# A change to a kernel

A Trainium2 kernel in raw Bass. Each change is traced through the code before it is run; then its result is given, and at the end why.

## The inputs

From the reference program:

~~~python
D_MODEL = 1024
BATCH = 1
SEQ = 256
DEPTH = 2
N_HEADS = 16
HEAD_DIM = D_MODEL // N_HEADS
N_KV_HEADS = 4
GROUP = N_HEADS // N_KV_HEADS
ROT_DIM = HEAD_DIM // 4
ROPE_THETA = 500000.0
WINDOW = 128
BLOCK = 128
CONV_WIDTH = D_MODEL
CONV_K = 3
D_FF = -(-8 * D_MODEL // (3 * 256)) * 256
Q_W = N_HEADS * HEAD_DIM
KV_W = N_KV_HEADS * HEAD_DIM
IN_COLS = Q_W + 2 * KV_W + 3 * CONV_WIDTH + 2 * D_MODEL
RMS_EPS = 1e-6
NEG_INF = -1e30
CHUNK = 64
N_A_LAYERS = DEPTH // 2
N_B_LAYERS = DEPTH - N_A_LAYERS
EPS = 1e-6
MA_HEADS = 8
MA_QK = 64
MA_V = D_MODEL // MA_HEADS
MA_CONV = 4
MA_QK_COLS = 2 * MA_HEADS * MA_QK
MA_PROJ = MA_QK_COLS + 2 * D_MODEL + 2 * MA_HEADS
SB_HEADS = 16
SB_DIM = D_MODEL // SB_HEADS
SB_BLOCK = 128
PEER_HEADS = 8
PEER_NKEYS = 128
PEER_EXPERTS = PEER_NKEYS * PEER_NKEYS
PEER_QDIM = 256
PEER_TOPK = 16
PEER_BLOCK = 128
_drawn_inputs = setup_inputs
def setup_inputs(seed=0):
    out = dict(first_inputs(seed))
    for name, value in second_inputs(seed + 1).items():
        if name != "x":
            out[name + "_2"] = value
    return out
def setup_inputs(seed=0):
    import zlib
    import numpy as np
    out = dict(_drawn_inputs(seed))
    spreads = {}
    factors = {'attn_sink': 8.0,
     'ada_b_2': 8.0,
     'norm_mix_g_2': 8.0,
     'norm_ffn_g_2': 8.0,
     'ma_hnorm_g_2': 8.0,
     'kv_ada_b_2': 8.0,
     'kv_norm_g_2': 8.0,
     'k_norm_g_2': 8.0,
     'sb_q_norm_g_2': 8.0}
    for name, (base, spread) in spreads.items():
        noise = np.random.default_rng([zlib.crc32(name.encode()), seed]).standard_normal(out[name].shape)
        drawn = base * np.exp(spread * noise) if base else spread * noise
        out[name] = __import__('jax').numpy.asarray(drawn.astype(out[name].dtype))
    for name, factor in factors.items():
        out[name] = (out[name] * factor).astype(out[name].dtype)
    return out
~~~

## The kernel

This version passes the check below. Parts that the changes do not touch are left out, as marked.

~~~python
import math
from contextlib import ExitStack
import numpy as np
import concourse.bass as bass
from concourse import mybir
F32 = mybir.dt.float32
F32R = mybir.dt.float32r
I32 = mybir.dt.int32
U32 = mybir.dt.uint32
ALU = mybir.AluOpType
ACT = mybir.ActivationFunctionType
AX = mybir.AxisListType
# ... lines 13 to 23 left out
WINDOW = 128
D_FF = 2816
FC = D_FF // P
EPS = 1e-6
NEG = -1e30
R, B = 3, 4
COLS = 512
SLOTS_A = 36
Q_S, KV_S, CB_S, CC_S, CX_S, GA_S, GB_S = 0, 2, 3, 5, 7, 9, 11
CONVP_S, ATTNP_S, OUT_S, FFN_S, DOWN_S = 13, 15, 17, 19, 30
Q0, KV0, CB0, CC0, CX0, GA0, GB0 = 0, 1024, 1536, 2560, 3584, 4608, 5632
DOWN_PIECES = [(0, 8), (8, 8), (16, 6)]
HALVES = 2 * SLOTS_A
HI, LEAD = 4, 3
FFN_H, DOWN_H = 2 * FFN_S, 2 * DOWN_S
ROWS_BY = [[(t, half) for t in range(NT) for half in range(2)], [(t, half) for half in range(2) for t in range(NT)]]
ROOTS = "abs_reciprocal_sqrt_and_small"
D_UNITS = 4 + 4 + 4 + 4 + 4 + FC - NT
A_UNITS = 4 + 2 + 4 + 6 + 4 + 4 + 4 + 4 + 1
TAIL = 4
G_PRE, G_FFN, CONVW = 0, KC, 2 * KC
NCOL = 2 * KC + 3 * KC
LSTM_HEADS, LSTM_QK, LSTM_V, LSTM_CONV = 8, 64, 128, 4
AHEAD = 4
WARM = {"begin": 14, "ffn input": 4, "lstm input": 11, "rotated columns": 7, "lstm gates": 5, "lstm output": 5}
PIECES_IN_HEADS = {0: (4, 0), 1: (4, 1), 2: (6, 0), 4: (6, 1)}
ROWS_IN_HEADS = {3: (0, 0), 5: (0, 1), 6: (1, 0), 7: (1, 1)}
GATE_ROWS = (2, 5, 11)
LATE_ROWS = ((2, 11), (0, 8))
SB_HEADS, SB_DIM = 16, 64
PEER_HEADS, NKEYS, TOPK = 8, 128, 16
EXPERTS = NKEYS * NKEYS
PAIR_BLOCKS, PAIRS = [(0, 0, 4, 16), (64, 4, 16, 4)], 112
assert all(j < 16 if i < 4 else j < 4 for i in range(TOPK) for j in range(TOPK) if (i + 1) * (j + 1) <= TOPK)
ADA_CHUNKS = 2 * 6 * KC + 2 * KC
ADA_LAYER = ADA_CHUNKS // DEPTH
KV_ADA = 2 * 6 * KC
PICKS = PEER_HEADS * TOPK
RING = 8
HALF_RING = RING // 2
EIGHT, PLACES = (0, 1, 2, 3, 8, 9, 4, 5), 10
EIGHTS = 4 * EIGHT
TEN = (6, 7) + EIGHT
ROW = [EIGHTS[q] if q < len(EIGHTS) else TEN[(q - len(EIGHTS)) % PLACES] for q in range(DEPTH * NT * PICKS)]
EARLIER = [[p for p in range(max(0, q - PLACES), q) if ROW[p] == ROW[q]][-1:] for q in range(len(ROW))]
TURN = [ROW[:q + 1].count(ROW[q]) for q in range(len(ROW))]
PART = 2
LAST = DEPTH * NT * PICKS - 1
PAIRED = LAST + 1 - PART
DIAGS = 16
HALF_TILE = P // 2
SIDES_FIRST = [(0,), (1, 2), (3,), (4, 5), (6, 7)]
SIDES_LATER = [(0, 1), (2, 3), (4, 5), (6, 7)]
CHOSEN = [[e * TOPK + k for es in (SIDES_LATER if tt else SIDES_FIRST) for k in range(TOPK) for e in es] for tt in range(DEPTH * NT)]
SIDE = [c // TOPK % 2 for tile in CHOSEN for c in tile]
FIRST_OF_SIDE = [tt * PICKS + SIDE[tt * PICKS:(tt + 1) * PICKS].index(s) for tt in range(DEPTH * NT) for s in range(2)]
LAST_OF_SIDE = [(tt + 1) * PICKS - 1 - SIDE[tt * PICKS:(tt + 1) * PICKS][::-1].index(s) for tt in range(DEPTH * NT) for s in range(2)]
CORE = 4
CHOICES = [[(0, 0, 1), (0, 1, 4), (0, 4, 8)], [(0, 0, 8)], [(1, 0, 4), (1, 4, 8)], [(1, 0, 4), (1, 4, 8)]]
CHOICES_BEFORE = [0, 3, 4, 6, 8]
def counted(first, steps):
    out = []
    for name, n in steps:
        first += n
        out.append((name, first))
    return dict(out)
QUERIES_BY = ((0, 0), (0, 1), (1, 0), (0, 2), (0, 3), (1, 2), (1, 1), (1, 3))
KEYS_BEFORE = (1, 2, 4, 8)
CHOICE_WORK = (6, 6, 8, 8, 8, 8, 6, 6, 8, 8, 5, 5, 5, 5, 6, 6, 6, 6, 5, 5, 6, 6, 3, 9, 9, 9, 9, 9, 9, 2)
SECOND_BEST = 21
def choice(name, n, calls=1, quiet=0):
    whole, done, out = calls * sum(CHOICE_WORK) - quiet, -quiet, []
    for i, w in enumerate(calls * CHOICE_WORK):
        out.append(((name, i), n * max(0, done + w) // whole - n * max(0, done) // whole))
        done += w
    return out
def groups_of(t):
    return [(("core", i), CORE) for i in range(len(STICK_GROUPS[t]) + 2)]
def plan_of(t):
    out, q, step = ((3, 3, 41), (2, 2, 20))[t]
# ... lines 104 to 111 stand in the diff
N_MIX, N_FFN, N_KV, LCONV = 0, 2 * KC, 4 * KC, 5 * KC
NCOL2 = 5 * KC + LSTM_CONV * KC
PEER_A_UNITS = 8 + 8 + 8 + 2
LSTM_A_UNITS = 6 + 4 + LSTM_HEADS + 4
TILE_A_UNITS = 10 + 2 + 2 + 4 + 4 + 4
A_BANKS = DEPTH * A_UNITS + 4 + LSTM_HEADS + 4
SLOTS_L, SLOTS_B, R2, SLOTS_T = 8, 12, 2, 12
STICK_GROUPS = [[[h + p + 2 * i for i in range(4)] for h in (0, 8) for p in range(2)],
                [[h + p + 2 * i for i in range(2)] for h in (0, 4, 8, 12) for p in range(2)]]
STICK_BEFORE = [0, len(STICK_GROUPS[0])]
PLAN = [counted(0, choice("part", 13, 1, sum(CHOICE_WORK) // 4) + [("between", 5)] + choice("rest", 25) + [("late", 1)] + choice("choose", 44)),
        plan_of(0), plan_of(1), counted(0, [("first", 2)] + choice("late", 40))]
assert max(max(p.values()) for p in PLAN) <= PICKS
BEGINS = [[min(p for p in range(PICKS) if h0 <= CHOSEN[tt][p] // TOPK < h1) for _, h0, h1 in CHOICES[tt]] for tt in range(DEPTH * NT)]
STICK_FULL = [DEPTH * A_UNITS + LSTM_A_UNITS + PEER_A_UNITS + TILE_A_UNITS * t + 11 for t in range(NT)]
def build(nc, ins, out):
    ctx = ExitStack()
    with ctx:
        def sem(name):
            return ctx.enter_context(nc.semaphore(name))
        def psum(name):
            return ctx.enter_context(nc.psum_tensor(name, [P, 512], F32))
        def sb(name, shape, dt=F32, stack=ctx):
            return stack.enter_context(nc.sbuf_tensor(name, shape, dt))
        def twice(name, shape, stack=ctx):
            with ExitStack() as once:
                plain = sb(name, shape, F32, once)
            return plain, sb(name + "_r", shape, F32R, stack)
        ident = sb("ident", [P, P])
        halves = sb("halves", [P, HALF_TILE])
        x = sb("x", [P, NT, D])
        normed = ExitStack()
        xn = sb("xn", [P, NT, D], F32, normed)
        normed.close()
        flo_b = sb("flo_b", [P, KC, SEQ], F32R)
        hT, hT_r = twice("hT", [P, KC, SEQ])
        wring, wring_r = twice("wring", [P, B, KC, COLS])
        adac = sb("adac", [P, ADA_CHUNKS])
        adal = sb("adal", [P, ADA_LAYER])
        cols2 = sb("cols2", [P, NCOL2])
        adab = sb("adab", [P, ADA_CHUNKS])
        rsb = sb("rsb", [P, 32])
        modA = sb("modA", [P, 5, KC])
        cols = sb("cols", [P, NCOL])
        ssx = sb("ssx", [P, NT])
        rsx = sb("rsx", [P, NT])
        ssm = sb("ssm", [P, NT, 2])
        rsm = sb("rsm", [P, NT])
        ms = sb("ms", [P, NT])
        junk = sb("junk", [P, D])
        rsv, rsa = sb("rsv", [P, 32]), sb("rsa", [P, 32])
        first = ExitStack()
        def sa(name, shape, dt=F32):
            return sb(name, shape, dt, first)
        post_gain = sa("rows", [P, 2, D])
        crow = sa("crow", [P, D])
        aring = sa("aring", [P, 2, D])
        mask8 = sa("mask8", [P, NT, SEQ])
        cs = sa("cs", [P, 2, NT, HALF])
        sinks = sa("sinks", [P, HEADS])
        silu = sa("silu", [P, 2, SEQ])
        att = ExitStack()
        def st(name, shape, dt=F32):
            return sb(name, shape, dt, att)
        cbT, cbT_r = twice("cbT", [P, KC, SEQ], att)
        ccT, ccT_r = twice("ccT", [P, KC, SEQ], att)
        sga = ccT
        uT, uT_r = twice("uT", [P, KC, SEQ + 2], att)
        cvt = st("cvt", [P, 2, SEQ])
        zrow = st("zrow", [P, NT, Q0 + CB0])
        roped = ExitStack()
        rt = sb("rt", [P, 4, NT * (HEADS + KV_HEADS) * HALF], F32, roped)
        kdup = sb("kdup", [P, NT, KV_HEADS, 2, HD], F32, roped)
        roped.close()
        S = st("S", [P, 2, NT, SEQ])
        PR = st("PR", [P, 2, NT, SEQ])
        PT = st("PT", [P, 2, NT, SEQ])
        qT, qT_r = twice("qT", [P, KC, SEQ], att)
        kT = st("kT", [P, KV_HEADS, SEQ])
        nm = st("nm", [P, HEADS, NT])
        rmx = st("rmx", [P, HEADS, NT])
        den = st("den", [P, HEADS, NT])
        es = st("es", [P, 4, NT])
        rden = st("rden", [P, NT, 4])
        sgb = st("sgb", [P, KC, SEQ])
        wtop = st("wtop", [P, HI // 2, KC // 2, COLS], F32R)
        att.close()
        fhi = sa("fhi", [P, FC, SEQ], F32R)
        hhi = sa("hhi", [P, KC, SEQ], F32R)
        hlo_raw, hlo = twice("hlo", [P, KC, SEQ], first)
        x_scaled = hlo_raw[:, :, :].rearrange("p k s -> p (k s)").rearrange("p (t d) -> p t d", t=NT)
        flo_a = sa("flo_a", [P, FC - KC, SEQ], F32R)
        first.close()
        def upper_of(n):
# ... lines 206 to 274 left out
        after = sk("after", [P, P])
# ... lines 276 to 385 left out
        def _(sp):
# ... lines 387 to 462 left out
        def _(pe):
# ... lines 464 to 544 left out
            for l in range(DEPTH):
# ... lines 546 to 727 left out
                def first_upper(t, n):
                    upper_split(n)
                    pe.wait_ge(hT_ready, 8 * l + 4 + 2 * t + n % 2 + 1)
                    w_hi, _ = weights_of(n)
# ... lines 732 to 735 left out
                def first_lower(t, n):
                    split(n)
                    _, w_lo = weights_of(n)
# ... lines 739 to 771 left out
                                banks.append(bank_d())
                            m = split_products(banks[c], n, c)
                            if n % 2:
                                m.then_inc(pd_full, 1)
                        half_done(n)
                split_row_outputs()
                assert (nd[0], na[0]) == ((l + 1) * D_UNITS + 2, (l + 1) * A_UNITS)
            def split(m):
                pe.wait_ge(wlo_ready, DEPTH * HALVES + m + 1)
            def tile_columns(bank, full, src):
                for half in range(2):
                    b = bank()
                    for i in range(4):
                        c = 4 * half + i
                        m = nc.tensor.transpose(b[:, i * P:(i + 1) * P], src[:, c * P:(c + 1) * P], ident[:, :])
                    m.then_inc(full, 1)
            def gate_row_half(c0, half):
                b = bank_a()
                for i in range(4):
                    c = c0 + 4 * half + i
                    m = nc.tensor.matmul(b[:, i * P:(i + 1) * P], adac[:, c:c + 1].to_broadcast([P, P]), ident[:, :],
                                         start=True, stop=True)
                m.then_inc(pa_full, 1)
            def gate_row(c0):
                for half in range(2):
                    gate_row_half(c0, half)
            def experts_first():
                def columns_of_tile(t):
                    pe.wait_ge(txn_ready, t + 1)
                    tile_columns(bank_d, pd_full, xn[:, t])
                def queries(t, j, after_column=lambda c: None):
                    m = SLOTS_L + j
                    if t == 0:
                        pe.wait_ge(w_in_slot[place_of(m)], landed_b(m))
                    b = bank_a()
                    for c in range(4):
                        for k in range(KC):
                            i = mm(b[:, c * P:(c + 1) * P], place(m)[:, k, c * P:(c + 1) * P], hT[:, k, t * P:(t + 1) * P],
                                   k == 0, k == KC - 1)
                        if c == 3:
                            i.then_inc(pa_full, 1)
                            owed[0] += t
                            settle()
                        after_column(c)
                def keys(t, q4):
                    pe.wait_ge(qp_ready, QUERIES_BY.index((t, q4)) + 1)
                    key_bank(lambda hp, cut: qp[t][:, hp, cut], q4)
                def out_rows(b, t, m):
                    if t == 0:
                        split(m)
                    i = rows_product(b, m, tile_of(y_hi, t), tile_of(y_lo, t),
                                     lambda k: k % 4 == 0 and pe.wait_ge(yT_ready, 2 * t + k // 4 + 1))
                    if t:
                        half_done(m)
                        if m % 2:
                            i.then_inc(late_rows, 1)
                    elif m % 2:
                        i.then_inc(pd_full, 1)
                def divided_queries(t, j):
                    queries(t, j, lambda c: weighted(0, EARLY_COLUMNS[t, j][c], False))
                b = bank_d()
                out_rows(b, 0, 12)
                out_rows(b, 0, 13)
                b = bank_d()
                out_rows(b, 0, 14)
                y_columns(1)
                out_rows(b, 0, 15)
                out_rows(pr[2], 1, 12)
                out_rows(pr[2], 1, 13)
                columns_of_tile(0)
                out_rows(pr[3], 1, 14)
                out_rows(pr[3], 1, 15)
                settle()
                pe.wait_ge(thT_ready, 1)
                queries(0, 0)
                columns_of_tile(1)
                pe.wait_ge(experts_in, 32)
                keys(0, 0)
                queries(0, 1)
                rows_back(0)
# ... lines 852 to 870 stand in the diff
                    cut = slice(t * P + s * HALF_TILE, t * P + (s + 1) * HALF_TILE)
                    for half in range(2):
                        b = bank_a()
                        for i in range(4):
                            for a in range(2):
                                m = nc.tensor.matmul(b[a * HALF_TILE:(a + 1) * HALF_TILE, i * P:(i + 1) * P], hT[:, 4 * half + i, cut], ident[:, :],
                                                     start=True, stop=True)
                        m.then_inc(pa_full, 1)
            def key_bank(q, q4):
                b = bank_a()
                for i in range(4):
                    s, half = i // 2, i % 2
                    cut = slice(s * HALF_TILE, (s + 1) * HALF_TILE)
                    for a in range(2):
                        m = nc.tensor.matmul(b[a * HALF_TILE:(a + 1) * HALF_TILE, i * P:(i + 1) * P], q(4 * q4 + 2 * a + half, cut),
                                             keysT[:, half, :], start=True, stop=True)
                m.then_inc(pa_full, 1)
            def key_scores(q):
                for q4 in range(4):
                    key_bank(q, q4)
            idle_products(WARM["lstm input"])
            for t in range(NT):
                for j in range(2):
                    b = bank_a()
                    for m in (2 * j, 2 * j + 1):
                        if t == 0:
                            pe.wait_ge(whi_ready, DEPTH * HALVES + m + 1)
                            if m == 2:
                                norm_transposes(DEPTH, 0, 1, bank_d, pd_full)
                        arrived = (lambda k: None) if m else lambda k, t=t: k % 4 == 0 and pe.wait_ge(hT_ready, 8 * DEPTH + 2 * t + k // 4 + 1)
                        lower_there = (lambda m=m: split(m)) if t == 0 else lambda: None
                        i = rows_product_late(b, m, tile_of(x_hi, t), tile_of(x_lo, t), arrived, lower_there)
                        if t:
                            half_done(m)
                    i.then_inc(pa_full, 1)
            for m in range(4, 8):
                split(m)
                b = bank_d()
                for c in range(2):
                    i = columns_product(b, m, c, seq_of(x_hi), seq_of(x_lo))
                i.then_inc(pd_full, 1)
                half_done(m)
            pe.wait_ge(wg_ready, 1)
            for g in range(2):
                for k in range(KC):
                    for q, (w, h) in enumerate(((wg_hi, x_hi), (wg_hi, x_lo), (wg_lo, x_hi))):
                        m = mm(pr[0][0:LSTM_HEADS, g * SEQ:(g + 1) * SEQ], w[:, k, g * LSTM_HEADS:(g + 1) * LSTM_HEADS], seq_of(h)(k),
                               k == 0 and q == 0, k == KC - 1 and q == 2)
            m.then_inc(if_full, 1)
            gate_bank = []
            def gate_piece(p, part=None):
                m, t = 8 + p // 2, p % NT
                if part != 1:
                    if t == 0:
                        split(m)
                    if m % 2 == 0:
                        gate_bank.append(bank_d())
                ks = range(KC) if part is None else range(part * (KC // 2), (part + 1) * (KC // 2))
                i = rows_product(gate_bank[p // 4 * NT + t], m, tile_of(x_hi, t), tile_of(x_lo, t), ks=ks)
                if part == 0:
                    return
                if m % 2:
                    i.then_inc(pd_full, 1)
                if t:
                    half_done(m)
            for p in range(AHEAD):
                gate_piece(p)
            settle()
            pe.wait_ge(if_exp, 1)
            for i in range(4):
                src = (gg, gm)[i // 2]
                m = nc.tensor.transpose(pr[1][:, i * LSTM_HEADS:(i + 1) * LSTM_HEADS], src[:, (i % 2) * P:(i % 2 + 1) * P],
                                        ident[0:LSTM_HEADS, 0:LSTM_HEADS])
            m.then_inc(gcol_full, 1)
            idle_products_in(pr[3], WARM["lstm gates"])
            pe.wait_ge(gcol_ready, 1)
            pe.wait_ge(qk_silu, KC // 2)
            pe.wait_ge(v_ready, 1)
            def lstm_scores(h):
                b0 = (h % 2) * LSTM_QK
# ... lines 951 to 990 left out
            def weighted(tt, k, late=True):
                until = tt * PICKS + (multiplied(k) if late else k)
                while multiplied_rows[0] < until:
                    q = multiplied_rows[0]
                    both = q + 1 < min(until, PAIRED) and SIDE[q] != SIDE[q + 1]
                    multiplied_rows[0] += 2 if both else 1
                    if q % PICKS == 0 and tt:
                        pe.wait_ge(sums_read, tt)
                    pe.wait_ge(diag_ready, multiplied_rows[0])
                    for half in range(2):
                        for p in range(q, multiplied_rows[0]):
                            side = slice(SIDE[p] * HALF_TILE, (SIDE[p] + 1) * HALF_TILE)
                            m = nc.tensor.matmul(pr[half][side, :], diag[:, p % DIAGS, :], row(p)[:, D + half * 512:D + (half + 1) * 512],
                                                 start=p in FIRST_OF_SIDE, stop=p in LAST_OF_SIDE)
                            if half:
                                m.then_inc(rows_free, 1)
                            elif p == LAST:
                                m.then_inc(sums_full, 1)
                if k == PICKS:
                    pe.drain().then_inc(sums_full, 1)
# ... lines 1011 to 1023 left out
            def second_layer(t):
                m0, cut = t * SLOTS_T, slice(t * P, (t + 1) * P)
                tt, at = 1 + t, PLAN[1 + t]
                weighted(tt, at["norm"])
                pe.wait_ge(txn_ready, NT + 2 * t + 1)
                tile_columns(bank_d, pd_full, xn[:, t])
                weighted(tt, at["col1"])
                pe.wait_ge(thT_ready, NT + 2 * t + 1)
                for j in range(6):
                    src = hkT[:, :, :] if j < 4 else hT[:, :, cut]
                    tile_rows(bank_a, pa_full, m0 + j, lambda k: src[:, k, :])
                    weighted(tt, at["in", j])
# ... lines 1036 to 1039 left out
                weighted(tt, at["heads"])
# ... lines 1041 to 1079 left out
                for i in range(len(groups) + 2):
# ... lines 1081 to 1084 left out
                    weighted(tt, at["core", i] - CORE // 2, False)
                    if i >= 2:
                        stick_values(i - 2)
                    weighted(tt, at["core", i], False)
                pe.wait_ge(ty_rows, t + 1)
                tile_columns(bank_a, pa_full, xn[:, t])
                weighted(tt, at["o"])
                pe.wait_ge(tyT_ready, t + 1)
                for j in (6, 7):
                    tile_rows(bank_d, pd_full, m0 + j, lambda k: hT[:, k, cut],
                              lambda j=j: t and weighted(tt, at["mid"] - (2 if j == 6 else 0), False))
                weighted(tt, at["fnorm"])
                pe.wait_ge(txn_ready, NT + 2 * t + 2)
                tile_columns(bank_d, pd_full, xn[:, t])
                weighted(tt, at["fcol1"])
                pe.wait_ge(thT_ready, NT + 2 * t + 2)
                rows_back(t)
                for j in range(8, 12):
# ... lines 1103 to 1111 left out
                    weighted(tt, at["q", j - 8])
                pe.wait_ge(qp_ready, 4 * NT + t + 1)
                key_scores(lambda hp, cut: qpt[:, hp, cut])
                weighted(tt, PICKS)
            experts_first()
            weighted(0, PICKS)
            for t in range(NT):
                second_layer(t)
            weighted(3, PICKS)
        @block.scalar
        def _(act):
# ... lines 1123 to 1224 left out
                        nc.scalar.activation(es[:, :, :], es[:, :, :], ACT.Exp).then_inc(es_ready, 1)
                n0 = 2 * CONVP_S + LEAD
                act.drain()
                nc.scalar.activation(sgb[:, :, :], sgb[:, :, :], ACT.Sigmoid).then_inc(sig_ready, 1)
                upper(l, n0)
                nc.scalar.activation(sga[:, :, :], sga[:, :, :], ACT.Sigmoid).then_inc(sig_ready, 1)
                for j in range(1, 4):
                    upper(l, n0 + j)
                for j in range(4):
                    nc.scalar.copy(o_hi[:, 2 * j:2 * j + 2, :].rearrange("p c n -> p (c n)"), take()).then_inc(o_split, 1)
                for j in range(4, 9):
                    upper(l, n0 + j)
                nc.scalar.preload_act_table_set(ROOTS)
                row_square(0, 0)
                row_square(0, 1)
                squares(2 * l + 1, 0)
                row_square(0, 2)
                upper(l, FFN_H)
                tile_upper(l, 1, 0)
                row_square(0, 3)
                upper(l, FFN_H + 1)
                squares(2 * l + 1, 1)
                tile_upper(l, 1, 1)
                upper(l, FFN_H + 2)
                for u in range(FC):
                    if u % 2 == 0:
                        upper(l, FFN_H + u + LEAD)
                    if u < NT:
                        act.wait_ge(first_full, l * NT + u + 1)
                    else:
                        act.wait_ge(pd_full, l * D_UNITS + D_UNITS - FC + u + 1)
                    act.wait_ge(silu_free, l * FC + u + 1)
                    nc.scalar.activation(silu[:, u % 2, :], (pr[u] if u < NT else pd[u % 2])[:, 0:SEQ], ACT.Silu).then_inc(silu_ready, 1)
                    if u % 2:
                        upper(l, FFN_H + u + LEAD)
                    if u == 3:
                        nc.scalar.copy(fhi[:, 0:2, :].rearrange("p c n -> p (c n)"), take()).then_inc(first_split, 1)
                for n in range(DOWN_H + LEAD, HALVES):
                    upper(l, n)
                nc.scalar.preload_act_table_set(ROOTS)
                for k in range(3):
                    row_square(1, k)
                upper(l + 1, 0)
                squares(2 * l + 2, 0)
                upper(l + 1, 1)
                if l + 1 < DEPTH:
                    act.wait_ge(half_used, l * HALVES + HALVES - 1 + HI)
                    tile_upper(l + 1, 0, 0)
                else:
                    act.wait_ge(mod_ready, 1)
                    act.wait_ge(half_used, l * HALVES + HALVES - 1 + HI)
                    tile_modulated(0)
                row_square(1, 3)
                if l + 1 < DEPTH:
                    upper(l + 1, 2)
                    upper(l + 1, 3)
                    squares(2 * l + 2, 1)
                    tile_upper(l + 1, 0, 1)
                else:
                    squares(2 * l + 2, 1)
                    upper(l + 1, 2)
                    v_rows(0, 0)
                    tile_modulated(1)
                    upper(l + 1, 3)
                assert na[0] == (l + 1) * A_UNITS + (1 if l + 1 == DEPTH else 0)
            def flat(v):
                return v.rearrange("p c n -> p (c n)")
            def experts_first():
                for t in range(NT):
                    tile_squares(t, mixed, True)
                def query(t, j):
                    nc.scalar.copy(flat(qp[t][:, 4 * j:4 * j + 4, :]), take()).then_inc(pa_free, 1)
                    act.drain().then_inc(qp_ready, 1)
                def key(t, q4):
                    nc.scalar.copy(flat((sc, sc1)[t][:, 4 * q4:4 * q4 + 4, :]), take()).then_inc(pa_free, 1)
                    act.drain().then_inc(sc_ready, 1)
                query(0, 0)
                key(0, 0)
                query(0, 1)
                exponents(0, 0, *CHOICES[0][0][1:])
# ... lines 1305 to 1332 stand in the diff
                for half in range(2):
                    gate_row_half(g, half)
            def tile_squares(t, done, seeded=False):
                act.wait_ge(done, t + 1)
                nc.scalar.activation(xn[:, t, :], x[:, t, :], ACT.Square, accum_out=ssx[:, t:t + 1])
                if seeded:
                    act.drain()
                    nc.scalar.activation(rsx[:, t:t + 1], ssx[:, t:t + 1], ACT.Abs_reciprocal_sqrt, bias=EPS, scale=1.0 / D)
                act.drain().then_inc(tss_ready, 1)
            def rows_back(t):
                for s in range(2):
                    for half in range(2):
                        nc.scalar.copy(hrow[:, t, s, half * 512:(half + 1) * 512], take()).then_inc(pa_free, 1)
            def exponents(n, t, h0, h1):
                act.wait_ge(g_arg, n + 1)
                nc.scalar.activation(wexp[:, t, h0:h1], wexp[:, t, h0:h1], ACT.Exp).then_inc(g_exp, 1)
            gated = [0]
            def last_gelu(q):
                i, c = q % PICKS, CHOSEN[q // PICKS][q % PICKS]
                act.wait_ge(dots_ready, PAIRED // PART + q - PAIRED + 1)
                nc.scalar.activation(gel[:, i:i + 1], dots[:, i:i + 1], ACT.Gelu)
                act.drain()
                nc.scalar.activation(gel[:, i:i + 1], gel[:, i:i + 1], ACT.Copy, scale=wexp[:, q // PICKS % NT, c // TOPK, c % TOPK:c % TOPK + 1])
                act.drain()
                act.wait_ge(rows_free, q - DIAGS + 1)
                nc.scalar.activation(diag[:, q % DIAGS, :], halves[:, :], ACT.Copy, scale=gel[:, i:i + 1]).then_inc(diag_ready, 1)
            def gelus(tt, k):
                while gated[0] < (tt * PICKS + k) // PART:
                    g = gated[0]
                    gated[0] += 1
                    p = g * PART % PICKS
                    if g * PART == PAIRED:
                        for q in range(PAIRED, LAST + 1):
                            last_gelu(q)
                        continue
                    act.wait_ge(dots_ready, g + 1)
                    nc.scalar.activation(gel[:, p:p + PART], dots[:, p:p + PART], ACT.Gelu)
                    act.drain()
                    for i in range(p, p + PART):
                        c = CHOSEN[g * PART // PICKS][i]
                        nc.scalar.activation(gel[:, i:i + 1], gel[:, i:i + 1], ACT.Copy,
                                             scale=wexp[:, g * PART // PICKS % NT, c // TOPK, c % TOPK:c % TOPK + 1])
                    act.drain()
                    for q in range(g * PART, (g + 1) * PART):
                        if q >= DIAGS:
                            act.wait_ge(rows_free, q - DIAGS + 1)
                        nc.scalar.activation(diag[:, q % DIAGS, :], halves[:, :], ACT.Copy, scale=gel[:, q % PICKS:q % PICKS + 1]).then_inc(diag_ready, 1)
            def silu_columns(j):
                act.wait_ge(qk_pre, j + 1)
                nc.scalar.activation(qkT[:, 2 * j:2 * j + 2, :], qkT[:, 2 * j:2 * j + 2, :], ACT.Silu).then_inc(qk_silu, 1)
            v_rows(1, 0)
            upper(DEPTH, 4)
            upper(DEPTH, 5)
            v_rows(0, 1)
            upper(DEPTH, 6)
            v_rows(1, 1)
            act.drain().then_inc(v_ready, 1)
            upper(DEPTH, 7)
            act.wait_ge(lstm_in, 64)
            nc.scalar.copy(wg_hi[:, :, :], wg[:, :, :]).then_inc(wg_split, 1)
            for m in range(8, 11):
                upper(DEPTH, m)
            for j in range(3):
                silu_columns(j)
            upper(DEPTH, 11)
            act.wait_ge(if_abs, 1)
            nc.scalar.activation(ge[:, :], ge[:, :], ACT.Exp, scale=-1.0)
            act.drain()
            nc.scalar.activation(gl[:, :], ge[:, :], ACT.Ln, bias=1.0).then_inc(if_log, 1)
            silu_columns(3)
            act.wait_ge(if_sum, 1)
            nc.scalar.activation(gm[:, :], gm[:, :], ACT.Exp, scale=-1.0).then_inc(if_exp, 1)
            upper(DEPTH, 12)
            upper(DEPTH, 13)
            def gate_tangents(w):
                u, t = 8 + w // 4 * NT + w % NT, w % NT
                act.wait_ge(pd_full, DEPTH * D_UNITS + u + 1)
                nc.scalar.activation(so[:, t, w // 4 * 512:(w // 4 + 1) * 512], pd[(DEPTH * D_UNITS + u) % 2][:, :], ACT.Tanh,
                                     scale=0.5).then_inc(pd_free, 1)
                act.drain().then_inc(so_ready, 1)
# ... lines 1413 to 1451 left out
            gelus(0, PLAN[0]["choose", SECOND_BEST])
            exponents(CHOICES_BEFORE[1], 1, 0, 8)
            gelus(0, PICKS)
            gelus(1, PLAN[1]["first"])
            def second_layer(t):
                tile_squares(t, experts_done)
                cut = slice(t * P, (t + 1) * P)
                tt, at = 1 + t, PLAN[1 + t]
                gelus(tt, at["col1"])
                for n, dst in enumerate((krow[:, :], vrow[:, t], qrow[:, :])):
                    for j in range(2):
# ... lines 1463 to 1465 left out
                        gelus(tt, at["in", 2 * n + j])
# ... lines 1467 to 1470 left out
                gelus(tt, at["heads"])
# ... lines 1472 to 1483 left out
                for i in range(len(groups) + 2):
                    gelus(tt, at["core", i])
# ... lines 1486 to 1496 left out
                gelus(tt, at["o"])
# ... lines 1498 to 1500 left out
                gelus(tt, at["out1"])
                tile_squares(t, stick_done)
                gelus(tt, at["fcol1"])
                rows_back(t)
                for j in range(4):
                    nc.scalar.copy(flat(qpt[:, 4 * j:4 * j + 4, :]), take()).then_inc(pa_free, 1)
                    gelus(tt, at["q", j])
# ... lines 1508 to 1511 left out
                for i, (_, h0, h1) in enumerate(CHOICES[2 + t][:2 - t]):
                    gelus(tt, at["choose", i * len(CHOICE_WORK) + SECOND_BEST])
                    exponents(CHOICES_BEFORE[2 + t] + i, t, h0, h1)
                gelus(tt, PICKS)
                gelus(tt + 1, PLAN[tt + 1]["first"])
            for t in range(NT):
                second_layer(t)
            gelus(3, PLAN[3]["late", SECOND_BEST])
            exponents(CHOICES_BEFORE[4] - 1, 1, *CHOICES[3][-1][1:])
            gelus(3, PICKS)
        @block.gpsimd
        def _(pool):
# ... lines 1524 to 1548 left out
        def _(dve):
# ... lines 1550 to 1560 left out
            def rsqrt(y, total, n, eps=EPS):
# ... lines 1562 to 1570 left out
                for _ in range(3):
# ... lines 1572 to 1590 left out
            def lower_half(n):
                (raw, hi), (lo, _) = half_of(n, wring), half_of(n, wring_r)
                nc.vector.tensor_tensor(lo, raw, hi, ALU.subtract).then_inc(wlo_ready, 1)
            def lower_part(l, n, part):
                dve.wait_ge(whi_ready, l * HALVES + n + 1)
                (raw, hi), (lo, _) = half_of(n, wring), half_of(n, wring_r)
                k = raw.shape[1] // 2
                c = slice(part * k, (part + 1) * k)
                m = nc.vector.tensor_tensor(lo[:, c], raw[:, c], hi[:, c], ALU.subtract)
                if part:
# ... lines 1601 to 1659 left out
            for l in range(DEPTH):
                nada = [0]
                def modulation(n):
                    for _ in range(n):
# ... lines 1664 to 1938 left out
            def add_gated(t, g, between, done):
                for half in range(2):
                    gated_half(t, g, half)
                    between(3)
# ... lines 1943 to 1952 left out
            def tile_modulated(outs, between=lambda n: None):
                for half in range(2):
# ... lines 1955 to 1962 left out
                    between(2)
                dve.sem_inc(thT_ready, 1)
            def tile_norm(t, k, outs, between):
                tile_normed(t, k)
                between(3)
                tile_modulated(outs, between)
# ... lines 1969 to 2044 left out
            def gate_of(t, half, part):
                c = half * 512 + part * 256
# ... lines 2047 to 2101 left out
            for part in range(2):
                gate_of(1, 1, part)
# ... lines 2104 to 2121 left out
            def top16(src, vals, idxs, lists, spread):
                for part in parts(lists, 2):
                    for i in part:
# ... lines 2125 to 2127 left out
                for part in parts(lists, 4):
                    for i in part:
# ... lines 2130 to 2133 left out
                for part in parts(lists, 2):
                    for i in part:
# ... lines 2136 to 2138 left out
                for part in parts(lists, 2):
                    for i in part:
# ... lines 2141 to 2143 left out
            def choose(n, t, spread=lambda: None):
                l, h0, h1 = [c for tile in CHOICES for c in tile][n]
# ... lines 2146 to 2221 left out
            def spread_over(tt, name):
                i = [0]
                def step():
                    picks(tt, PLAN[tt][name, i[0]])
                    i[0] += 1
                return step
            def finish(tt):
                t = tt % NT
                if tt + 1 < DEPTH * NT:
                    picks(tt + 1, PLAN[tt + 1]["first"])
# ... lines 2232 to 2247 left out
            choose(0, 0)
            choose(1, 0, spread_over(0, "part"))
            picks(0, PLAN[0]["between"])
            choose(2, 0, spread_over(0, "rest"))
            picks(0, PLAN[0]["late"])
            choose(3, 1, spread_over(0, "choose"))
            picks(0, PICKS)
            finish(0)
            def second_layer(t):
                tt, at = 1 + t, PLAN[1 + t]
# ... lines 2258 to 2318 left out
                between = spread_over(tt, "choose")
                for i in range(len(CHOICES[2 + t]) - t):
                    choose(CHOICES_BEFORE[2 + t] + i, t, between)
# ... lines 2322 to 2325 left out
            choose(CHOICES_BEFORE[4] - 1, 1, spread_over(3, "late"))
# ... lines 2327 to 2390 left out
~~~

## The check

Each version is built for the chip and then run in the instruction-level simulator with its race detector on. The run must end, and the outputs must be finite and agree with the reference within bounds. A version can fail by a data race, a semaphore race, a deadlock, NaN or inf, wrong values, a read of memory that it has not written, or a refusal by the build. The simulator fills memory that was never written with NaN and refuses most reads of bytes that still belong to an earlier tile. The race detector takes semaphore waits and drains, with what follows from them, as order. Queue order serves between TensorE's matmuls and transposes, except in the row-tile case below; on another engine it does not order a compute instruction's write after an earlier compute instruction's read, whatever the distance. It also counts as data races, when nothing orders them, two engines on one PSUM bank and 32-partition quadrant, reads included; two matmuls from different row tiles of one tiling mode into one bank and quadrant; and two Pool instructions in which different Q7 cores both read or both write the same 16 partitions, the cores being counted from each operand's start partition. A wait on an engine's compute instruction covers its earlier compute instructions. Most reads of SBUF or PSUM bytes last written under another tensor's name are refused, padding included.

## Change 1, to the kernel above

~~~diff
--- before.py
+++ after.py
@@ -104,8 +104,8 @@
     return counted(0, [("first", 2), ("norm", 2), ("cols", 4), ("col0", 2), ("col1", 2)] + [(("in", j), 3) for j in range(6)]
                    + [("heads", 2)] + groups_of(t) + [("o", 2), ("mid", 4 * t), ("out0", out), ("out1", out), ("fnorm", 2), ("fcols", 2), ("fcol0", 1), ("fcol1", 1)]
                    + [(("q", j), q) for j in range(4)] + [("keys", 5)] + choice("choose", step, 2 - t))
-EARLY_FIRST, EARLY_KEYS = 2, (28, 30, 32, 34)
-EARLY_COLUMNS = {(0, 3): (4, 6, 8, 10), (1, 2): (12, 14, 16, 18), (1, 1): (18, 20, 20, 22), (1, 3): (22, 24, 24, 26)}
+EARLY_COLUMNS = {(0, 2): (0, 0, 2, 4), (0, 3): (8, 10, 14, 16), (1, 2): (18, 20, 20, 24), (1, 1): (28, 30, 32, 34), (1, 3): (42, 44, 46, 48)}
+ROWS_BACK, EARLY_KEYS, EARLY_GATES = 40, (50, 52, 54, 56), (60, 64)
 def multiplied(k):
     return k if k == PICKS else max(0, (k - 1) // PART * PART)
 S2 = DEPTH * SLOTS_A
@@ -852,19 +852,20 @@
                 keys(0, 1)
                 pe.wait_ge(thT_ready, 2)
                 queries(1, 0)
-                queries(0, 2)
-                weighted(0, EARLY_FIRST, False)
+                divided_queries(0, 2)
                 keys(0, 2)
                 divided_queries(0, 3)
-                rows_back(1)
                 keys(0, 3)
                 divided_queries(1, 2)
                 divided_queries(1, 1)
+                weighted(0, ROWS_BACK, False)
+                rows_back(1)
                 divided_queries(1, 3)
                 for q4 in range(4):
+                    weighted(0, EARLY_KEYS[q4], False)
                     keys(1, q4)
-                    weighted(0, EARLY_KEYS[q4], False)
-                for _, c in LATE_ROWS:
+                for k, (_, c) in zip(EARLY_GATES, LATE_ROWS):
+                    weighted(0, k, False)
                     gate_row(c * KC)
             def rows_back(t):
                 for s in range(2):
@@ -1305,28 +1306,33 @@
                 rows_back(0)
                 key(0, 1)
                 query(1, 0)
-                gelus(0, EARLY_FIRST)
+                gelus(0, EARLY_COLUMNS[0, 2][2])
                 query(0, 2)
+                gelus(0, EARLY_COLUMNS[0, 2][3])
                 key(0, 2)
                 gelus(0, PLAN[0]["part", SECOND_BEST])
                 exponents(1, 0, *CHOICES[0][1][1:])
+                gelus(0, EARLY_COLUMNS[0, 3][2])
+                query(0, 3)
                 gelus(0, EARLY_COLUMNS[0, 3][3])
-                query(0, 3)
+                key(0, 3)
+                gelus(0, EARLY_COLUMNS[1, 2][2])
+                query(1, 2)
+                gelus(0, EARLY_COLUMNS[1, 1][2])
+                query(1, 1)
+                gelus(0, EARLY_COLUMNS[1, 1][3])
+                gelus(0, PLAN[0]["rest", SECOND_BEST])
+                exponents(2, 0, *CHOICES[0][2][1:])
+                gelus(0, ROWS_BACK)
                 rows_back(1)
-                key(0, 3)
-                gelus(0, EARLY_COLUMNS[1, 2][3])
-                query(1, 2)
-                gelus(0, EARLY_COLUMNS[1, 1][3])
-                query(1, 1)
-                gelus(0, EARLY_COLUMNS[1, 3][3])
+                gelus(0, EARLY_COLUMNS[1, 3][2])
                 query(1, 3)
                 for q4 in range(4):
                     gelus(0, EARLY_KEYS[q4])
                     key(1, q4)
-                for g, _ in LATE_ROWS:
+                for k, (g, _) in zip(EARLY_GATES, LATE_ROWS):
+                    gelus(0, k)
                     gate_rows(g)
-                gelus(0, PLAN[0]["rest", SECOND_BEST])
-                exponents(2, 0, *CHOICES[0][2][1:])
             def gate_row_half(g, half):
                 nc.scalar.copy(grows[:, g, half * 512:(half + 1) * 512], take()).then_inc(pa_free, 1)
             def gate_rows(g):
~~~

### Trace

1. The diff, hunk by hunk.
 - Constants: `EARLY_FIRST` goes. `EARLY_COLUMNS` gains (0, 2) and its targets grow, up to 48. `ROWS_BACK` = 40 and `EARLY_GATES` = (60, 64) are new. `EARLY_KEYS` becomes (50, 52, 54, 56).
 - TensorE `experts_first`: `queries(0, 2)` becomes divided; `rows_back(1)` moves behind `divided_queries(1, 1)`, after `weighted(0, 40, False)`; each `weighted(0, EARLY_KEYS[q4], False)` moves in front of its `keys(1, q4)`; a `weighted` precedes each gate row. It touches the bank_a banks, pr[0], pr[1], `diag`, `pa_full`, `diag_ready`.
 - ScalarE `experts_first`: `gelus` targets follow, `rows_back(1)` moves likewise, and the `gelus`/`exponents(2, ...)` pair moves ahead of it. It touches `hrow`, `wexp`, `gel`, `pa_free`, `dots_ready`, `g_arg`.

2. Does the order of bank_a fills still match ScalarE's `take()` order? TensorE fills q(0,0), k(0,0), q(0,1), rows 0, k(0,1), q(1,0), q(0,2), k(0,2), q(0,3), k(0,3), q(1,2), q(1,1), rows 1, q(1,3), k(1,0..3), gates. ScalarE takes the same sequence, line for line. `QUERIES_BY` is ((0,0),(0,1),(1,0),(0,2),(0,3),(1,2),(1,1),(1,3)), the order of the `query` calls, so `qp_ready` indices hold.

3. Removed and added names: `EARLY_FIRST` appeared in one TensorE line and one ScalarE line, both removed. `zip(EARLY_GATES, LATE_ROWS)` has two items on each side. `EARLY_COLUMNS[0, 2]` exists for both readers. No operand or shape is new.

4. How many dots has VectorE produced at each point? `PLAN[0]` counts choice("part") 13, between 5, "rest" 25, late 1, "choose" 44: running ends 13, 18, 43, 44, 88. VectorE runs `choose(0, 0)`, `choose(1, 0, part)`, `picks(0, between)`, `choose(2, 0, rest)`, `picks(0, late)`, `choose(3, 1, choose)`. Thus 44 is the target when `choose(3, 1, ...)` starts.

5. What do the calls of `choose` need? `KEYS_BEFORE = (1, 2, 4, 8)` has one entry for each of calls 0 to 3, matching key banks: head 0 from the first, heads 1-3 from two, all of tile 0 from four, and `CHOICES[1] = [(0, 0, 8)]`, all heads of tile 1, from eight. The body of `choose`, with its wait, is left out. The work itself is `top16` on tile 1's scores, which ScalarE copies into `sc1` in `key(1, q4)`, so it cannot precede those copies.

6. First trips of the new targets. Query (0, 2): `weighted` at 0, 0, 2, 4. The bank of `keys(0, 1)` came before, so call 1 (two banks) can run and give up to 13, then 18 after "between". ScalarE has `gelus(0, 2)` before `query(0, 2)`, then `gelus(0, 4)` before `key(0, 2)`. Targets 2 and 4 are reachable.
 Query (0, 3): 8, 10, 14, 16, with ScalarE `gelus(0, 14)`, take, `gelus(0, 16)`, `key(0, 3)`. In `queries`, `i.then_inc(pa_full, 1)` at c == 3 precedes `after_column(3)`, so the take after 14 is matched. 16 does not exceed 18, and `keys(0, 3)`, the fourth bank, is not needed below 18. No cycle here.

7. Middle trips. With four banks in, "rest" carries 18 to 43. Query (1, 2) goes to 24, (1, 1) to 34. `PLAN[0]["rest", 21]`: CHOICE_WORK sums to 197, its first 22 entries to 138, so 18 + 25*138//197 = 18 + 17 = 35; that is 17 pairs, so `gelus` stops at 34 dots just before `exponents(2, ...)`. Call 2 publishes its argument without any tile 1 key. `ROWS_BACK` = 40 is below 43. All reachable.

8. Last trips: query (1, 3) has 42, 44, 46, 48. Is 46 reachable before any `keys(1, q4)`? TensorE at c == 2 calls `weighted(0, 46, False)`, which does `pe.wait_ge(diag_ready, multiplied_rows[0])` up to 46. ScalarE at the same place runs `gelus(0, 46)`: pair g = 22 does `act.wait_ge(dots_ready, g + 1)`, that is 23 pairs, 46 dots. VectorE's target stands at 44 on entering `choose(3, 1, ...)`. More dots come from `spread_over(0, "choose")` inside that call, whose steps follow top16 parts on `sc1`.

9. Could the call emit two picks before needing all tile 1 keys? The `top16` loops split lists 2, 4, 2, 2, matching the first ten CHOICE_WORK entries. Step 0 target: 44 + 44*6//197 = 45; step 1: 44 + 44*12//197 = 46. Reaching 46 requires both halves of the first pass over the lists, so all of `sc1`, even if waits were staged within the call. All of `sc1` needs `keys(1, 3)` on TensorE and `key(1, 3)` on ScalarE, both later in their queues than the 46 wait.

10. Following the cycle: VectorE waits for `sc_ready` 8 with at most 44 or 45 dots. Only four key banks have been copied. ScalarE waits for `dots_ready` 23 before `query(1, 3)`. TensorE waits for `diag_ready` 46, which ScalarE writes after that wait. `key(1, 0)` then follows `gelus(0, 50)` too. None can advance. The Trainium skill states ScalarE and VectorE queues are strict FIFO and that matmuls go in program order, so nothing later passes the wait.

11. The old values avoid this: columns reached 26, and the targets before `keys(1, 3)` reached 32, all under 44; 34 was asked only after it. The 50 to 56 and 60, 64 targets repeat the same fault further on.

12. The remaining place, `rows_back(1)` moved: it writes `hrow[:, 1]`, whose printed plan use is tile tt = 1, begun in `finish(0)` after 88 and more picks. The reader's wait is left out, so no finding rests on it.

13. Weighing: the cycle at query (1, 3), target 46 against 44 dots available without tile 1 keys, holds on every schedule and precedes anything at `hrow`. The forecast is a deadlock of TensorE, ScalarE and VectorE; the exact place of the wait in `choose` is unseen, and either placement leads there.

Verdict before the run: it deadlocks (chance of passing: 4 in 100).

### Result

The version deadlocked.

~~~text
DeadlockException: Deadlock detected!
simulate(): machine quiescent with 53 timeline(s) still parked — deadlock:
  core 0 I-12727: parked on SemWait { wait: SyncWait { sync_type: semaphore, id: 240, ant_name: Some("dots_ready"), wait_mode: sem_ge_imm, wait_value: Some(23), wait_reg: None }, receive_overhead_ns: 8 }
  core 0 I-15646: parked on SemWait { wait: SyncWait { sync_type: semaphore, id: 217, ant_name: Some("rows_free"), wait_mode: sem_ge_imm, wait_value: Some(45), wait_reg: None }, receive_overhead_ns: 8 }
  core 0 I-20762: parked on SemWait { wait: SyncWait { sync_type: semaphore, id: 213, ant_name: Some("sc_ready"), wait_mode: sem_ge_imm, wait_value: Some(8), wait_reg: None }, receive_overhead_ns: 7 }
[cut]
~~~

## Trying a fix

Steps 8 to 11 found it: `dots_ready` 23 is ScalarE's wait for 46 dots, and `sc_ready` 8 VectorE's in `choose(3, 1, ...)`, at 44. `rows_free` 45 likely follows; the message is cut. Targets ahead of `keys(1, 3)`, `EARLY_KEYS` included, must not pass 44.

~~~diff
--- before.py
+++ after.py
@@ -105,6 +105,6 @@
                    + [("heads", 2)] + groups_of(t) + [("o", 2), ("mid", 4 * t), ("out0", out), ("out1", out), ("fnorm", 2), ("fcols", 2), ("fcol0", 1), ("fcol1", 1)]
                    + [(("q", j), q) for j in range(4)] + [("keys", 5)] + choice("choose", step, 2 - t))
-EARLY_COLUMNS = {(0, 2): (0, 0, 2, 4), (0, 3): (8, 10, 14, 16), (1, 2): (18, 20, 20, 24), (1, 1): (28, 30, 32, 34), (1, 3): (42, 44, 46, 48)}
-ROWS_BACK, EARLY_KEYS, EARLY_GATES = 40, (50, 52, 54, 56), (60, 64)
+EARLY_COLUMNS = {(0, 2): (0, 0, 2, 4), (0, 3): (8, 10, 14, 16), (1, 2): (18, 20, 20, 24), (1, 1): (28, 30, 32, 34), (1, 3): (42, 44, 44, 44)}
+ROWS_BACK, EARLY_KEYS, EARLY_GATES = 40, (44, 44, 44, 44), (60, 64)
 def multiplied(k):
     return k if k == PICKS else max(0, (k - 1) // PART * PART)
~~~

The 44 dots come before `choose(3, 1, ...)`, so the remaining waits ahead of `keys(1, 3)` need no score of tile 1. The gate targets 60 and 64 follow all eight key banks and stay below 74, where `exponents` of call 3 is due. `rows_back(1)` still precedes `key(1, 3)`, whose `sc_ready` likely covers `hrow`. The left-out wait of its reader and the bodies of `picks` and `choose` remain the risk, a small one. Chance of passing: 87 in 100.

The patched version passed the check.

The run confirms that the patch cures the cycle; the patched version was not run on a chip. "must not pass 44" holds only with `PLAN[0]` as printed. Given up is the spreading past 44 rows ahead of the key banks: after 44 at c == 1, the later `weighted` calls there add nothing, and 44 to 60 fall to the first gate. Raising `("late", 1)` is another place to mend it. `hrow`'s cover was guessed at from left-out lines.

## Why change 1 failed

A wait on a running count may stand ahead of a phase's inputs, in the queue of an engine that makes them, only if the count is reachable without those inputs. The rule follows from the code's waits and the Trainium skill's strict FIFO for ScalarE and VectorE. Before the change, the targets ahead of tile 1's last key bank ended at 32 on TensorE and at 34 on ScalarE. A chip would hang too (not run): the skill's hang page names unsatisfiable semaphore waits as a cause.

The trace in hindsight. Steps 8 to 10 decided it. Step 9 rested on left-out lines of `choose`; the `sc_ready` 8 wait settles that doubt.

Step 11 is false in "60, 64 targets repeat the same fault". Those waits follow `keys(1, 3)` and `key(1, 3)`, when `sc_ready` can reach 8 and `choose(3, ...)` can carry picks to 88. The patched version keeps both and passes.

Step 11's "34 was asked only after it" holds on TensorE only: the old ScalarE loop ran `gelus(0, 34)` before `key(1, 3)`, still under 44.

Step 12 also leaned on left-out lines and drew no finding.

Step 13's "precedes anything at `hrow`" is false as written: on ScalarE's queue the `rows_back(1)` copies into `hrow[:, 1]` come before `gelus(0, 46)`. The forecast does not rest on it.

To carry over. When a change raises the targets of waits that stand ahead of the inputs of the phase that raises the count, or moves waits there, compare every target with the count reachable without those inputs, on each engine's queue.
